# A change to a kernel

A Trainium2 kernel in raw Bass. Each change is traced through the code before it is run; then its result is given, and at the end why.

## The inputs

From the reference program:

~~~python
D_MODEL = 2048
BATCH = 1
SEQ = 256
DEPTH = 1
HEAD_DIM = 128
N_HEADS = D_MODEL // HEAD_DIM
N_HEADS_DIL = (3 * N_HEADS) // 8
N_HEADS_NSA = N_HEADS - N_HEADS_DIL
NSA_KV_GROUPS = 2
NSA_GROUP = N_HEADS_NSA // NSA_KV_GROUPS
N_NSA_BRANCHES = 3
DIL_PAIRS = ((128, 1), (512, 4), (2048, 16))
CMP_BLOCK = 32
CMP_STRIDE = 16
CMP_HIDDEN = 256
SEL_BLOCK = 64
N_SELECT = 16
NSA_WINDOW = 512
D_FF = 5632
ROPE_THETA = 10000.0
QBLK = 128
LN_EPS = 1e-5
NEG = -1e30
FORCE_BONUS = 1e4
D_DIL = N_HEADS_DIL * HEAD_DIM
D_NSA = N_HEADS_NSA * HEAD_DIM
KV_W = NSA_KV_GROUPS * HEAD_DIM
IN_COLS = 3 * D_DIL + D_NSA + 6 * KV_W + N_HEADS_NSA * N_NSA_BRANCHES
kernel_name = "hybrid_dilated_nsa_macaron_deepnorm"
_drawn_inputs = setup_inputs
def setup_inputs(seed: int = 0) -> dict:
    key = jax.random.key(seed)
    ks = jax.random.split(key, 24)
    beta = (8.0 * DEPTH) ** -0.25
    nrm = jax.random.normal
    f32 = jnp.float32
    return {
        "x": nrm(ks[0], (BATCH, SEQ, D_MODEL), f32),
        "positions": jnp.broadcast_to(jnp.arange(SEQ, dtype=jnp.int32), (BATCH, SEQ)),
        "ln1_g": 1.0 + 0.02 * nrm(ks[1], (DEPTH, D_MODEL), f32),
        "ln1_b": 0.02 * nrm(ks[2], (DEPTH, D_MODEL), f32),
        "ffn1_w1": nrm(ks[3], (DEPTH, D_MODEL, D_FF), f32) * D_MODEL ** -0.5,
        "ffn1_w3": nrm(ks[4], (DEPTH, D_MODEL, D_FF), f32) * D_MODEL ** -0.5,
        "ffn1_w2": nrm(ks[5], (DEPTH, D_FF, D_MODEL), f32) * D_FF ** -0.5 * beta,
        "w_in": nrm(ks[6], (DEPTH, D_MODEL, IN_COLS), f32) * D_MODEL ** -0.5,
        "gate_b": 0.1 * nrm(ks[7], (DEPTH, N_HEADS_NSA * N_NSA_BRANCHES), f32),
        "cmp_pe": 0.1 * nrm(ks[8], (DEPTH, 2, CMP_BLOCK, HEAD_DIM), f32),
        "cmp_w1": nrm(ks[9], (DEPTH, 2, CMP_BLOCK * HEAD_DIM, CMP_HIDDEN), f32) * (CMP_BLOCK * HEAD_DIM) ** -0.5,
        "cmp_b1": 0.02 * nrm(ks[10], (DEPTH, 2, CMP_HIDDEN), f32),
        "cmp_w2": nrm(ks[11], (DEPTH, 2, CMP_HIDDEN, HEAD_DIM), f32) * CMP_HIDDEN ** -0.5,
        "cmp_b2": 0.02 * nrm(ks[12], (DEPTH, 2, HEAD_DIM), f32),
        "w_out": nrm(ks[13], (DEPTH, D_MODEL, D_MODEL), f32) * D_MODEL ** -0.5 * beta,
        "ln2_g": 1.0 + 0.02 * nrm(ks[14], (DEPTH, D_MODEL), f32),
        "ln2_b": 0.02 * nrm(ks[15], (DEPTH, D_MODEL), f32),
        "ffn2_w1": nrm(ks[16], (DEPTH, D_MODEL, D_FF), f32) * D_MODEL ** -0.5,
        "ffn2_w3": nrm(ks[17], (DEPTH, D_MODEL, D_FF), f32) * D_MODEL ** -0.5,
        "ffn2_w2": nrm(ks[18], (DEPTH, D_FF, D_MODEL), f32) * D_FF ** -0.5 * beta,
        "ln3_g": 1.0 + 0.02 * nrm(ks[19], (DEPTH, D_MODEL), f32),
        "ln3_b": 0.02 * nrm(ks[20], (DEPTH, D_MODEL), f32),
    }
def setup_inputs(seed=0):
    import zlib
    import numpy as np
    out = dict(_drawn_inputs(seed))
    spreads = {}
    factors = {'ln1_g': 2.674,
     'gate_b': 8.0,
     'cmp_pe': 5.36,
     'cmp_b1': 36.083,
     'cmp_b2': 29.485,
     'ln2_g': 2.756,
     'ln2_b': 2.716,
     'ln3_g': 8.485,
     'ln3_b': 8.364,
     'ln1_b': 4.588}
    for name, (base, spread) in spreads.items():
        noise = np.random.default_rng([zlib.crc32(name.encode()), seed]).standard_normal(out[name].shape)
        drawn = base * np.exp(spread * noise) if base else spread * noise
        out[name] = jnp.asarray(drawn.astype(out[name].dtype))
    for name, factor in factors.items():
        out[name] = (out[name] * factor).astype(out[name].dtype)
    return out
~~~

## The kernel

This version passes the check below. Parts that the changes do not touch are left out, as marked.

~~~python
from contextlib import ExitStack
import concourse.bass as bass
from concourse import mybir
F32 = mybir.dt.float32
F32R = mybir.dt.float32r
I32 = mybir.dt.int32
ALU = mybir.AluOpType
ACT = mybir.ActivationFunctionType
AX = mybir.AxisListType
P = 128
SEQ = 256
NT = SEQ // P
DM = 2048
KT = DM // P
DFF = 5632
FT = DFF // P
HD = 128
N_DIL = 6
N_NSA = 10
KV_GROUPS = 2
NSA_GROUP = N_NSA // KV_GROUPS
N_BRANCH = 3
N_GATE = N_NSA * N_BRANCH
CMP_BLOCK = 32
CMP_STRIDE = 16
CMP_HIDDEN = 256
N_CMP = (SEQ - CMP_BLOCK) // CMP_STRIDE + 1
ROWS_CMP = KV_GROUPS * N_CMP
IN_COLS = 5150
GATE_COL = IN_COLS - N_GATE
SCALE = float(HD) ** -0.5
# ... lines 32 to 34 left out
BN = 512
# ... lines 36 to 54 left out
PROJ_FROM = [3584, 4096, 4608, 2048, 2560, 3072, 0, 512, 1024, 1536]
COL_KC, COL_VC, COL_KS, COL_VS, COL_KW, COL_VW = range(0, 1536, 256)
COL_VA_TAIL, COL_QN, COL_QA, COL_KA, COL_VA = 1536, 1792, 3072, 3840, 4608
# ... lines 58 to 78 stand in the diff
    base = (nc.sbuf_base + 63) // 64 * 64
    def at(name, shape, dt, offset):
        return nc.alloc_sbuf_tensor_at(name, shape, dt, offset=base + offset)
    o = 0
    resid = at("resid", [P, NT, DM], F32, o)
    o += NT * DM * 4
    xT_hi = at("xT_hi", [P, KT, SEQ], F32R, o)
# ... lines 86 to 98 left out
    w_lo = at("w_lo", [P, SPLITS, BK, BN], F32R, o)
    o += SPLITS * BK * BN * 4
    SMALL = o
    silu = at("silu", [P, NT, UP_COLS], F32, o)
    gated = at("gated", [P, NT, UP_COLS], F32, o + 2048)
    turned_f32 = at("turned_f32", [P, 2, BN], F32, o)
    dmask = at("dmask", [P, SEQ], F32, o)
# ... lines 106 to 114 stand in the diff
    o += 512
    vecs = at("vecs", [P, P], F32, o)
    vecsT = at("vecsT", [P, P], F32, o + 512)
    o += 1024
    cos_t = at("cos_t", [P, NT, HD // 2], F32, o)
    sin_t = at("sin_t", [P, NT, HD // 2], F32, o + 512)
# ... lines 121 to 125 left out
    mv = at("mv", [P, NT, 2], F32, o)
    std = at("std", [P, NT], F32, o + 32)
    rstd = at("rstd", [P, NT], F32, o + 64)
# ... lines 129 to 135 left out
    proj = at("proj", [P, NT, PROJ_COLS], F32, o)
    o += NT * PROJ_COLS * 4
    FREE = o
# ... lines 139 to 150 left out
    flat = at("flat", [P, CMP_BLOCK, ROWS_CMP], F32, FREE)
    bc1 = at("bc1", [P, 2, BC], F32, o)
    rt = at("rt", [P, 2, 2, 2, HD // 2], F32, o)
    hid_sum = at("hid_sum", [ROWS_CMP, 2, CMP_HIDDEN], F32, o + 2048)
    gatesT = at("gatesT", [N_GATE, SEQ], F32, o + 4096)
    flat_now_hi = at("flat_now_hi", [P, CMP_K, ROWS_CMP], F32R, FREE + 24576)
    flat_now_lo = at("flat_now_lo", [P, CMP_K, ROWS_CMP], F32R, FREE + 24576 + 1024)
# ... lines 158 to 171 stand in the diff
    cpr = at("cpr", [P, NT, N_NSA, N_CMP], F32, o + 2432)
    cst = at("cst", [P, 4, NT, N_NSA], F32, o + 3648)
    o += 3968
    hidT = at("hidT", [P, 2, 2, ROWS_CMP], F32, o)
    o += 512
    kcT = at("kcT", [P, KV_GROUPS, N_CMP], F32, o)
# ... lines 178 to 186 stand in the diff
    bc2 = at("bc2", [P, 2, BC], F32, LN_BC2)
    pos_i = at("pos_i", [P, NT + 2], I32, HT)
    pos_f = at("pos_f", [P, NT + 2], F32, HT + 32)
    invf_bc = at("invf_bc", [P, HD // 2], F32, HT + 64)
    ang = at("ang", [P, 3, HD // 2], F32, HT + 1024)
    turns = at("turns", [P, 3, HD // 2], F32, HT + 2048)
    red = at("red", [P, 2, 3, HD // 2], F32, HT + 3072)
    b1rows = at("b1rows", [4, P], F32, HT + 5120)
    with ExitStack() as ctx:
        bank = [ctx.enter_context(nc.psum_tensor(f"bank{i}", [P, 512], F32)) for i in range(8)]
        def sem(name):
            return ctx.enter_context(nc.semaphore(name))
        stage_full = [sem(f"stage_full{s}") for s in range(STAGES)]
        hi_ready, lo_ready, block_used = sem("hi_ready"), sem("lo_ready"), sem("block_used")
        x_loaded = [sem(f"x_loaded{q}") for q in range(4)]
        vecs_loaded, pos_loaded = sem("vecs_loaded"), sem("pos_loaded")
        attn_loaded, wg_loaded, bc_loaded = sem("attn_loaded"), sem("wg_loaded"), sem("bc_loaded")
        cstage_full, cw2_loaded, ln3_loaded = sem("cstage_full"), sem("cw2_loaded"), sem("ln3_loaded")
        out_stored = sem("out_stored")
        ident_ready, vecs_turned, vecs_ready = sem("ident_ready"), sem("vecs_turned"), sem("vecs_ready")
        pos_step, red_ready, trig_ready = sem("pos_step"), sem("red_ready"), sem("trig_ready")
        in_turned, in_full, in_hi, in_ready = sem("in_turned"), sem("in_full"), sem("in_hi"), sem("in_ready")
        stat_step, aggr_ready, std_ready, rstd_ready, z_ready = (
            sem("stat_step"), sem("aggr_ready"), sem("std_ready"), sem("rstd_ready"), sem("z_ready"))
        resid_step, resid_ready = sem("resid_step"), sem("resid_ready")
        silu_ready, gated_ready, hid_turned, hT_hi_ready, hT_ready = (
            sem("silu_ready"), sem("gated_ready"), sem("hid_turned"), sem("hT_hi_ready"), sem("hT_ready"))
        down_added, out_added = sem("down_added"), sem("out_added")
        proj_copied_a, proj_copied_v, wg_hi_ready, wg_ready = (
            sem("proj_copied_a"), sem("proj_copied_v"), sem("wg_hi_ready"), sem("wg_ready"))
        gate_summed, gatesT_ready, gates_turned, gates_ready = (
            sem("gate_summed"), sem("gatesT_ready"), sem("gates_turned"), sem("gates_ready"))
        tok_turned, tok_copied, flat_step, flat_ready = (
            sem("tok_turned"), sem("tok_copied"), sem("flat_step"), sem("flat_ready"))
        c_hi_ready, c_lo_ready, c_used, hid_added = (
            sem("c_hi_ready"), sem("c_lo_ready"), sem("c_used"), sem("hid_added"))
        rope_step, roped = sem("rope_step"), sem("roped")
        qk_turned, qk_even, qk_odd = sem("qk_turned"), sem("qk_even"), sem("qk_odd")
        sums_turned, hidT_ready, kvc_summed, kvc_step, kvc_ready = (
            sem("sums_turned"), sem("hidT_ready"), sem("kvc_summed"), sem("kvc_step"), sem("kvc_ready"))
        kc_turned, kcT_ready, cmp_scored, cmp_step, cmp_shifted, cmp_exp, cmp_ready = (
            sem("kc_turned"), sem("kcT_ready"), sem("cmp_scored"), sem("cmp_step"), sem("cmp_shifted"),
            sem("cmp_exp"), sem("cmp_ready"))
# ... lines 230 to 245 stand in the diff
        @block.sync
        def _(sp):
            def slot_free(q, s):
# ... lines 249 to 290 left out
            for q in range(4):
                for t in range(NT):
                    sp.wait_ge(final_ready[t], q + 1)
                    sp.dma_start(out[0, t * P:(t + 1) * P, q * BN:(q + 1) * BN],
                                 resid[:, t, q * BN:(q + 1) * BN]).then_inc(out_stored, 16)
            sp.wait_ge(out_stored, 16 * 4 * NT)
        @block.tensor
        def _(pe):
# ... lines 299 to 302 left out
            def split_block(accs, src, q, s, kt, n, first, last):
                pe.wait_ge(lo_ready, 4 * q + s + 1)
                for k in range(n):
                    for t in range(NT):
                        col = slice(t * P, (t + 1) * P)
                        mm = product(accs[t][:, :], (src[0][:, kt + k, col], src[1][:, kt + k, col]),
# ... lines 309 to 313 left out
            T = bank[4]
            def turn_quarter(n0, q, src_ready):
                src_ready(q)
                for j in (2 * q, 2 * q + 1):
# ... lines 318 to 320 left out
                    for k in range(2):
                        for t in range(NT):
                            mm = pe.transpose(bank[5 + n % 2][:, k * SEQ + t * P:k * SEQ + (t + 1) * P],
                                              resid[:, t, (2 * j + k) * P:(2 * j + k + 1) * P], ident[:, :])
                    mm.then_inc(in_turned, 1)
            def turn_hidden(m):
                pe.wait_ge(gated_ready, m + 1)
                pe.wait_ge(hT_ready, m + 1)
                for f in range(UP_F):
                    for t in range(NT):
                        mm = pe.transpose(T[:, f * SEQ + t * P:f * SEQ + (t + 1) * P],
# ... lines 332 to 351 left out
            def down(q0, m0, d0):
                with pe.Fori(0, DOWN_CHUNKS // 2) as i:
# ... lines 354 to 361 left out
                    pe.wait_ge(down_added, d0 + 2 * i + 2)
# ... lines 363 to 367 left out
            pe.transpose(bank[7][:, P:P + 4], b1rows[:, :], ident[0:4, 0:4]).then_inc(vecs_turned, 1)
# ... lines 369 to 373 left out
            def compress(cb):
                pe.wait_ge(c_lo_ready, cb + 1)
                pe.wait_ge(hid_added, cb + 1)
                for k in range(CMP_K):
                    mm = product(bank[7][0:ROWS_CMP, 0:CMP_HIDDEN], (flat_now_hi[:, k, :], flat_now_lo[:, k, :]),
                                 (c_hi[:, k, :], c_lo[:, k, :]), k == 0, k == CMP_K - 1)
                mm.then_inc(c_used, 1)
            first_chunk(Q_PROJ, KT // 2, lambda q: pe.wait_ge(z_ready, q + 1))
# ... lines 382 to 384 left out
            for a in range(4):
                for t in range(NT):
                    mm = pe.transpose(bank[5 + a // 2][:, (a % 2) * SEQ + t * P:(a % 2) * SEQ + (t + 1) * P],
                                      proj[:, t, a * HD:(a + 1) * HD], ident[:, :])
            mm.then_inc(tok_turned, 1)
            split_block(B, xT, Q_PROJ + 1, 1, BK, BK, False, False)
            pe.wait_ge(wg_ready, 1)
            for k in range(KT):
                mm = product(T[0:N_GATE, 0:SEQ], (wg_hi[:, k, :], wg_lo[:, k, :]),
                             (xT_hi[:, k, :], xT_lo[:, k, :]), k == 0, k == KT - 1)
            mm.then_inc(gate_summed, 1)
# ... lines 396 to 398 left out
            for t in range(NT):
                mm = pe.transpose(T[:, SEQ + t * 32:SEQ + t * 32 + N_GATE], gatesT[:, t * P:(t + 1) * P],
                                  ident[0:N_GATE, 0:N_GATE])
            mm.then_inc(gates_turned, 1)
# ... lines 403 to 410 left out
            for a in range(4):
                mm = pe.transpose(bank[5][:, a * 32:a * 32 + ROWS_CMP],
# ... lines 413 to 471 stand in the diff
                if step == STEP_CMP_OUT:
                    pe.wait_ge(hidT_ready, 4)
                    pe.wait_ge(cw2_loaded, 32)
# ... lines 475 to 497 stand in the diff
                if step >= LAG_PV:
                    values(step - LAG_PV)
            pe.wait_ge(mix_ready, N_DIL + N_NSA)
            with pe.Fori(0, OUT_CHUNKS // 2) as i:
                for j, accs in enumerate((A, B)):
                    if j == 1:
                        pe.wait_ge(out_added, 2 * i + 1)
                    for s in range(STAGES):
                        split_block(accs, xT, Q_OUT + 2 * i + j, s, s * BK, BK, s == 0, s == STAGES - 1)
                pe.wait_ge(out_added, 2 * i + 2)
            first_chunk(Q_UP2, KT, lambda q: pe.wait_ge(z_ready, 4 + q + 1))
# ... lines 509 to 511 left out
        def _(act):
            def hi(q, s):
# ... lines 514 to 516 left out
                act.activation(w_hi[:, s % SPLITS, :, :], stage[:, s, :, :], ACT.Copy).then_inc(hi_ready, 1)
            def full_quarter(n0, q, vec):
                for j in (2 * q, 2 * q + 1):
# ... lines 520 to 527 left out
                    for k in range(2):
                        kt = 2 * j + k
                        a = act.activation(turned_f32[:, n % 2, k * SEQ:(k + 1) * SEQ],
                                           bank[5 + n % 2][:, k * SEQ:(k + 1) * SEQ], ACT.Identity,
                                           scale=vecsT[:, vec + kt:vec + kt + 1],
                                           bias=vecsT[:, vec + KT + kt:vec + KT + kt + 1])
# ... lines 534 to 577 left out
            for a, start in enumerate((0, CMP_BLOCK - CMP_STRIDE)):
                tok = positions[0, start:start + N_CMP * CMP_STRIDE].rearrange("(n c) -> n c", c=CMP_STRIDE)
                col = (0, CMP_STRIDE - 1)[a]
# ... lines 581 to 600 left out
            def compress_hi(i, j):
# ... lines 602 to 605 left out
                act.activation(c_hi[:, :, :], cstage[:, :, :], ACT.Copy).then_inc(c_hi_ready, 1)
# ... lines 607 to 644 left out
            for j in range(2):
                for half in range(2):
# ... lines 647 to 690 stand in the diff
                    hi(Q_OUT + n + b // STAGES, b % STAGES)
            std_of(1)
# ... lines 693 to 698 left out
            for q in range(4):
                piece = resid[:, 1, q * BN:(q + 1) * BN]
                act.activation(piece, piece, ACT.Identity, scale=rstd[:, 1:2], bias=nmr[:, 1:2]
                               ).then_inc(z_ready, 1)
        @block.vector
        def _(dve):
            A, B = bank[0:2], bank[2:4]
            def lo(q, s):
                dve.wait_ge(hi_ready, 4 * q + s + 1)
                dve.tensor_tensor(w_lo[:, s % SPLITS, :, :], stage[:, s, :, :], w_hi[:, s % SPLITS, :, :],
                                  ALU.subtract).then_inc(lo_ready, 1)
            def split_quarter(n0, q):
                for j in (2 * q, 2 * q + 1):
# ... lines 712 to 716 left out
                    dve.tensor_tensor(xT_lo[:, 2 * j:2 * j + 2, :], src, xT_hi[:, 2 * j:2 * j + 2, :],
                                      ALU.subtract).then_inc(in_ready, 1)
            def hidden_lo(m, f):
                dve.wait_ge(hT_hi_ready, m + 1)
                part = (slice(None), bass.ds(f, UP_F), slice(None))
                dve.tensor_tensor(hT_lo[part], bank[4][:, :].rearrange("p (f n) -> p f n", f=UP_F),
                                  hT_hi[part], ALU.subtract).then_inc(hT_ready, 1)
            def first_blocks(q, n0, vec=0, between=()):
# ... lines 725 to 730 stand in the diff
                split_quarter(n0, 2)
                lo(q, 2)
# ... lines 733 to 759 left out
            def add(accs, q_end, n, factor, added):
# ... lines 761 to 766 left out
            def stats(n, added, a0):
                cols = bass.ds(n * BN, BN)
                dve.wait_ge(added, a0 + n + 2)
                for t in range(NT):
                    a = dve.bn_stats(bn[:, t, bass.ds(n, 1), :].rearrange("p a s -> p (a s)"), resid[:, t, cols])
                a.then_inc(stat_step, 1)
            def down_step(q0, n, accs, a0, last=False):
                per = DOWN_BLOCKS // STAGES
# ... lines 775 to 783 stand in the diff
                    a = dve.bn_aggr(mv[:, t, :], bn[:, t, :, :].rearrange("p c s -> p (c s)"))
                a.then_inc(aggr_ready, 1)
                dve.wait_ge(std_ready, l + 1)
# ... lines 787 to 798 stand in the diff
                steps[0] += 1
                dve.wait_ge(pos_step, steps[0])
            for counter in (hT_ready, down_added, out_added):
# ... lines 802 to 833 left out
            def proj_step(p, accs, between=None, cmp=None):
# ... lines 835 to 839 left out
                dve.tensor_copy(proj[:, 1, bass.ds(p * BN, BN)], accs[1][:, :]).then_inc(proj_copied_v, 1)
                if cmp is not None:
# ... lines 842 to 844 left out
                    dve.tensor_tensor(hid_sum[:, j, :], bank[7][0:ROWS_CMP, 0:CMP_HIDDEN], hid_sum[:, j, :],
                                      ALU.add).then_inc(hid_added, 1)
# ... lines 847 to 869 left out
            dve.tensor_copy(gates[:, :, :], bank[4][:, SEQ:SEQ + 64].rearrange("p (t n) -> p t n", n=32)[
                :, :, 0:N_GATE]).then_inc(gates_ready, 1)
# ... lines 872 to 904 stand in the diff
                                  ).then_inc(mix_ready, 1)
            def chain(sem_, count):
# ... lines 907 to 910 left out
                return go
            def compressed_kv():
# ... lines 913 to 919 stand in the diff
                sin = cos_c[0:N_CMP, 1, :].unsqueeze(1).unsqueeze(1).broadcast_to([N_CMP, KV_GROUPS, 2, HD // 2])
                dve.tensor_tensor(crt[:, 0], k, cos, ALU.mult)
                go(dve.tensor_tensor(crt[:, 1], k, sin, ALU.mult))
                dve.tensor_tensor(k[:, :, 0, :], crt[:, 0, :, 0, :], crt[:, 1, :, 1, :], ALU.subtract)
                dve.tensor_tensor(k[:, :, 1, :], crt[:, 0, :, 1, :], crt[:, 1, :, 0, :], ALU.add
# ... lines 925 to 934 stand in the diff
                go(dve.tensor_reduce(cst[:, 0], csc[:, :, :, :], AX.X, ALU.max))
                dve.tensor_tensor(csc[:, :, :, :], csc[:, :, :, :],
                                  cst[:, 0].unsqueeze(3).broadcast_to([P, NT, N_NSA, N_CMP]), ALU.subtract
                                  ).then_inc(cmp_shifted, 1)
            def compressed_softmax_b():
                go = chain(cmp_step, [2])
                dve.wait_ge(cmp_exp, 1)
                for t in range(NT):
                    a = dve.tensor_tensor(cex[:, t], cex[:, t],
                                          cmpm[:, 1, t, :].unsqueeze(1).broadcast_to([P, N_NSA, N_CMP]), ALU.mult)
                go(a)
                go(dve.tensor_reduce(cst[:, 1], cex[:, :, :, :], AX.X, ALU.add))
                go(dve.tensor_scalar(cst[:, 2], cst[:, 1], 1e-30, None, ALU.max))
                go(dve.reciprocal(cst[:, 1], cst[:, 2]))
                go(dve.tensor_tensor(cst[:, 3], cst[:, 1],
                                     gates[:, :, :].rearrange("p t (h b) -> p t h b", b=N_BRANCH)[:, :, :, 0],
                                     ALU.mult))
                dve.tensor_tensor(cpr[:, :, :, :], cex[:, :, :, :],
# ... lines 953 to 979 stand in the diff
                    q = Q_OUT + 2 * i + j
                    lo(q, 2)
# ... lines 982 to 989 stand in the diff
            lo(Q_DOWN2, 1)
            for n in range(DOWN_CHUNKS):
                down_step(Q_DOWN2, n, (A, B)[n % 2], DOWN_CHUNKS, n == DOWN_CHUNKS - 1)
            norm(2, 12)
            dve.reciprocal(rstd[:, :], std[:, :]).then_inc(inv_ready, 1)
            dve.wait_ge(inv_ready, NU + 1)
            dve.scalar_tensor_tensor(out=nmr[:, :], in0=mv[:, :, 0], scalar=-1.0, in1=rstd[:, :],
                                     op0=ALU.mult, op1=ALU.mult).then_inc(rstd_ready, 1)
            dve.wait_ge(ln3_loaded, 32)
            for q in range(4):
                cols = slice(q * BN, (q + 1) * BN)
                piece = resid[:, 0, cols]
                dve.scalar_tensor_tensor(out=piece, in0=piece, scalar=mv[:, 0, 0:1], in1=ln3_g_bc[:, cols],
                                         op0=ALU.subtract, op1=ALU.mult).then_inc(final_step, 1)
                dve.wait_ge(z_ready, 8 + q + 1)
# ... lines 1005 to 1007 left out
                dve.scalar_tensor_tensor(out=piece, in0=piece, scalar=rstd[:, 0:1], in1=ln3_b_bc[:, cols],
                                         op0=ALU.mult, op1=ALU.add).then_inc(final_ready[0], 1)
        @block.gpsimd
        def _(pool):
            pool.memset(eps_t[:, :], EPS)
            pool.memset(ident[:, :], 0.0).then_inc(ident_ready, 1)
# ... lines 1014 to 1020 left out
            def scale_resid(g, b, bc, turned, n_before):
                pool.wait_ge(in_turned, turned)
                for q in range(DM // BC):
# ... lines 1024 to 1030 left out
                    pool.tensor_scalar(bc[:, :, :], bc[:, :, :], ALPHA, None, ALU.mult).then_inc(resid_step, 1)
# ... lines 1032 to 1049 left out
            pool.tensor_tensor(wg_lo[:, :, :], wg[:, :, :], wg_hi[:, :, :], ALU.subtract).then_inc(wg_ready, 1)
# ... lines 1051 to 1074 left out
            for p, col, heads in ROPE_RUNS:
                pool.wait_ge(proj_copied_a, p + 1)
                pool.wait_ge(proj_copied_v, p + 1)
                for t in range(NT):
                    cos = cos_t[:, t, :].unsqueeze(1).unsqueeze(1).broadcast_to([P, 2, 2, HD // 2])
                    sin = sin_t[:, t, :].unsqueeze(1).unsqueeze(1).broadcast_to([P, 2, 2, HD // 2])
                    for h in range(0, heads, 2):
# ... lines 1082 to 1085 left out
                        pool.tensor_tensor(rt[:, 1], v, sin, ALU.mult).then_inc(rope_step, 1)
                        pool.wait_ge(rope_step, 2 * n + 1)
                        pool.tensor_tensor(v[:, :, 0, :], rt[:, 0, :, 0, :], rt[:, 1, :, 1, :], ALU.subtract)
                        pool.tensor_tensor(v[:, :, 1, :], rt[:, 0, :, 1, :], rt[:, 1, :, 0, :], ALU.add
                                           ).then_inc(rope_step, 1)
                        n += 1
                pool.wait_ge(rope_step, 2 * n)
                pool.sem_inc(roped, 1)
            pool.wait_ge(c_used, CMP_BLOCKS + 1)
# ... lines 1095 to 1108 stand in the diff
            pool.dma_start(ln3_g_bc[:, :], ln3_g[0:1, :].broadcast_to([P, DM])).then_inc(ln3_loaded, 16)
            pool.dma_start(ln3_b_bc[:, :], ln3_b[0:1, :].broadcast_to([P, DM])).then_inc(ln3_loaded, 16)
            pool.wait_ge(ln3_loaded, 32)
            for q in range(4):
                piece = resid[:, 1, q * BN:(q + 1) * BN]
# ... lines 1114 to 1118 left out
def _constants():
# ... lines 1120 to 1125 left out
    dil = np.where((d >= 0) & (count > 0), np.log(np.maximum(count, 1)) / SCALE, -1e30).astype(f)
# ... lines 1127 to 1145 left out
~~~

## The check

Each version is built for the chip and then run in the instruction-level simulator with its race detector on. The run must end, and the outputs must be finite and agree with the reference within bounds. A version can fail by a data race, a semaphore race, a deadlock, NaN or inf, wrong values, a read of memory that it has not written, or a refusal by the build. The simulator fills memory that was never written with NaN and refuses most reads of bytes that still belong to an earlier tile.

## Change 1, to the kernel above

~~~diff
--- before.py
+++ after.py
@@ -58,21 +58,28 @@
 PROJ_COLS = PROJ_CHUNKS * BN
 ROPE_RUNS = [(1, COL_KS, 2), (2, COL_KW, 2), (3, COL_QN, 2), (4, 2048, 4), (5, 2560, 4),
              (6, 3072, 4), (7, 3584, 4), (8, 4096, 4)]
-TURNED = [COL_KS, COL_KS + HD, COL_KW, COL_KW + HD] + list(range(COL_QN, COL_VA, HD))
-T_KS, T_KW, T_QN, T_QA, T_KA = 0, 2, 4, 14, 20
+_DIL = [(COL_QA + h * HD, COL_KA + h * HD) for h in range(N_DIL)]
+_NSA_Q = [(COL_QN + h * HD, COL_QN + (h + 1) * HD) for h in range(0, N_NSA, 2)]
+_NSA_K = [(COL_KS, COL_KS + HD), (COL_KW, COL_KW + HD)]
+PAIRS = [_DIL[0], _DIL[1], _DIL[2], _NSA_Q[0], _DIL[3], _NSA_Q[1], _DIL[4], _NSA_Q[2], _DIL[5], _NSA_Q[3],
+         _NSA_Q[4], _NSA_K[0], _NSA_K[1]]
+PAIRS_FIRST = (0, 2)
+PAIRS_AT = {0: (2, 4), 1: (4, 6), 2: (6, 8), 3: (8, 11), 4: (11, 13)}
+T_OF = {col: i for i, col in enumerate(c for pair in PAIRS for c in pair)}
 CMP_K = 8
 CMP_BLOCKS = 2 * CMP_BLOCK // CMP_K
 TWO_PI_1, TWO_PI_2 = 6.28125, 0.0019350051879882812
 TWO_PI_3 = 6.283185307179586 - TWO_PI_1 - TWO_PI_2
 PI = 3.1415925
 MAGIC = 12582912.0
-UNITS = [(h, t, "dil") for h in range(N_DIL) for t in range(NT)]
-UNITS += [(N_DIL + h, t, b) for h in range(N_NSA) for t in range(NT) for b in ("slc", "win")]
+UNITS = [(h, "dil") for h in range(N_DIL)]
+UNITS += [(N_DIL + h, b) for h in range(N_NSA) for b in ("slc", "win")]
 NU = len(UNITS)
 HEAD_LAST = {h: max(u for u in range(NU) if UNITS[u][0] == h) for h in range(N_DIL + N_NSA)}
-LAG_TURN, LAG_PV = 4, 5
-E_RING, MASKED_RING = 6, 3
-STEP_CMP_OUT, STEP_CMP_TURN, STEP_CMP_SCORE = 1, 5, 7
+TRI = 3 * P
+LAG_TURN, LAG_PV, LAG_MIX = 2, 3, 4
+E_RING = 4
+STEP_CMP_OUT, STEP_CMP_TURN, STEP_CMP_SCORE = 1, 3, (4, 5)
 def layer(nc, x, positions, ln1_g, ln1_b, ffn1_w1, ffn1_w3, ffn1_w2, w_in, gate_b, cmp_pe, cmp_w1,
           cmp_b1, cmp_w2, cmp_b2, w_out, ln2_g, ln2_b, ffn2_w1, ffn2_w3, ffn2_w2, ln3_g, ln3_b,
           inv_freq, dil_mask, causal_mask, cmp_mask, out):
@@ -106,9 +113,9 @@
     cmask = at("cmask", [P, SEQ], F32, o + 1024)
     cmpm = at("cmpm", [P, 2, NT, N_CMP], F32, o + 2048)
     gates = at("gates", [P, NT, N_GATE], F32, o + 2304)
-    negmax = at("negmax", [P, NU], F32, o + 2912)
-    rowsum = at("rowsum", [P, NU], F32, o + 3136)
-    rinv = at("rinv", [P, NU], F32, o + 3360)
+    negmax = at("negmax", [P, NU, NT], F32, o + 2912)
+    rowsum = at("rowsum", [P, NU, NT], F32, o + 3136)
+    rinv = at("rinv", [P, NU, NT], F32, o + 3360)
     gate_bT = at("gate_bT", [N_GATE, 1], F32, o + 3584)
     o += 4096
     ident = at("ident", [P, P], F32, o)
@@ -158,14 +165,12 @@
     o += 5120
     assert o <= HT + 2 * FT * SEQ * 4
     o = FREE
-    qkT = at("qkT", [P, len(TURNED), SEQ], F32, o)
-    o += len(TURNED) * SEQ * 4
-    masked = at("masked", [P, MASKED_RING, SEQ], F32, o)
-    o += MASKED_RING * SEQ * 4
-    probs = at("probs", [P, E_RING, SEQ], F32, o)
-    o += E_RING * SEQ * 4
-    probsT = at("probsT", [P, 2, NT, P], F32, o)
-    o += 2048
+    qkT = at("qkT", [P, len(T_OF), SEQ], F32, o)
+    o += len(T_OF) * SEQ * 4
+    probs = at("probs", [P, E_RING, TRI], F32, o)
+    o += E_RING * TRI * 4
+    probsT = at("probsT", [P, 2, TRI], F32, o)
+    o += 2 * TRI * 4
     csc = at("csc", [P, NT, N_NSA, N_CMP], F32, o)
     cex = at("cex", [P, NT, N_NSA, N_CMP], F32, o + 1216)
     crt = at("crt", [N_CMP, 2, KV_GROUPS, 2, HD // 2], F32, o)
@@ -178,9 +183,8 @@
     o += 128
     cw2 = at("cw2", [P, 4, HD], F32, o)
     o += 2048
-    cprT = at("cprT", [N_CMP, 2, P], F32, o)
-    o += 1024
-    assert o <= FREE + 44032 + 2048
+    cprT = at("cprT", [N_CMP, 2, SEQ], F32, o)
+    o += 2048
     kvc = at("kvc", [N_CMP, 4, HD], F32, o)
     b2_bc = at("b2_bc", [N_CMP, 2, HD], F32, FREE + 48128)
     assert o + 2048 <= FREE + 48128
@@ -230,16 +234,17 @@
         scored, masked_ready, exp_ready, inv_ready, probs_ready = (
             sem("scored"), sem("masked_ready"), sem("exp_ready"), sem("inv_ready"),
             sem("probs_ready"))
-        probs_turned, probsT_ready, valued = (
-            sem("probs_turned"), [sem("probsT_ready0"), sem("probsT_ready1")], sem("valued"))
+        probs_turned, probsT_even, probsT_odd, valued = (
+            sem("probs_turned"), sem("probsT_even"), sem("probsT_odd"), sem("valued"))
         mix_hi_ready, mix_ready = sem("mix_hi_ready"), sem("mix_ready")
         final_step, final_g = sem("final_step"), sem("final_g")
         final_ready = [sem("final_ready0"), sem("final_ready1")]
         def flat_rows(i, j):
             return bass.ds(CMP_K * i + j * CMP_BLOCK, CMP_K)
         def taken(u):
-            t = UNITS[u][1]
-            return probsT_ready[t], sum(UNITS[v][1] == t for v in range(u + 1))
+            return (probsT_odd if u % 2 else probsT_even), u // 2 + 1
+        def pair_copied(n):
+            return (qk_odd if n % 2 else qk_even), n // 2 + 1
         block = ctx.enter_context(nc.Block())
         def rows(w, kt, n):
             return w[kt * P:(kt + n) * P, :].rearrange("(k p) n -> p k n", p=P)
@@ -413,59 +418,69 @@
                                   hid_sum[:, a // 2, (a % 2) * P:(a % 2 + 1) * P],
                                   ident[0:ROWS_CMP, 0:ROWS_CMP])
             mm.then_inc(sums_turned, 1)
-            for n in range(len(TURNED) // 2):
-                if n >= 2:
-                    pe.wait_ge(qk_odd if n % 2 else qk_even, n // 2)
-                for a in range(2):
-                    for t in range(NT):
-                        col = TURNED[2 * n + a]
-                        mm = pe.transpose(bank[6 + n % 2][:, a * SEQ + t * P:a * SEQ + (t + 1) * P],
-                                          proj[:, t, col:col + HD], ident[:, :])
-                mm.then_inc(qk_turned, 1)
-            pe.wait_ge(qk_even, 7)
-            pe.wait_ge(qk_odd, 6)
+            def turn_pairs(first, end):
+                for n in range(first, end):
+                    if n >= 2:
+                        pe.wait_ge(*pair_copied(n - 2))
+                    for a in range(2):
+                        for t in range(NT):
+                            col = PAIRS[n][a]
+                            mm = pe.transpose(bank[6 + n % 2][:, a * SEQ + t * P:a * SEQ + (t + 1) * P],
+                                              proj[:, t, col:col + HD], ident[:, :])
+                    mm.then_inc(qk_turned, 1)
+            turn_pairs(*PAIRS_FIRST)
             pe.wait_ge(gates_ready, 1)
             pe.wait_ge(proj_copied_a, PROJ_CHUNKS)
             pe.wait_ge(proj_copied_v, PROJ_CHUNKS)
-            def q_slot(h):
-                return T_QA + h if h < N_DIL else T_QN + h - N_DIL
             def scores(u):
-                h, t, br = UNITS[u]
-                k = {"dil": T_KA + h, "slc": T_KS + (h - N_DIL) // NSA_GROUP,
-                     "win": T_KW + (h - N_DIL) // NSA_GROUP}[br]
+                h, br = UNITS[u]
+                g = (h - N_DIL) // NSA_GROUP
+                q = T_OF[COL_QA + h * HD if br == "dil" else COL_QN + (h - N_DIL) * HD]
+                k = T_OF[{"dil": COL_KA + h * HD, "slc": COL_KS + g * HD, "win": COL_KW + g * HD}[br]]
+                pe.wait_ge(*pair_copied(q // 2))
+                pe.wait_ge(*pair_copied(k // 2))
                 if u >= 2:
-                    pe.wait_ge(masked_ready, u - 1)
-                n = (t + 1) * P
-                pe.matmul(bank[u % 2][:, 0:n], qkT[:, q_slot(h), t * P:(t + 1) * P], qkT[:, k, 0:n],
-                          start=True, stop=True).then_inc(scored, 1)
+                    pe.wait_ge(masked_ready, NT * (u - 1))
+                for t in range(NT):
+                    mm = pe.matmul(bank[u % 2][:, t * P:(2 * t + 1) * P], qkT[:, q, t * P:(t + 1) * P],
+                                   qkT[:, k, 0:(t + 1) * P], start=True, stop=True)
+                mm.then_inc(scored, 1)
             def turn_probs(u):
-                h, t, br = UNITS[u]
+                h, br = UNITS[u]
                 pe.wait_ge(probs_ready, u + 1)
                 if u >= 2:
                     pe.wait_ge(*taken(u - 2))
-                for k in range(t + 1):
-                    mm = pe.transpose(bank[2 + u % 2][:, k * P:(k + 1) * P],
-                                      probs[:, u % E_RING, k * P:(k + 1) * P], ident[:, :])
                 if br == "slc":
-                    pe.wait_ge(cmp_ready, 1)
-                    mm = pe.transpose(bank[2 + u % 2][0:N_CMP, 2 * P:3 * P], cpr[:, t, h - N_DIL, :],
-                                      ident[:, :])
+                    if h == N_DIL:
+                        pe.wait_ge(cmp_ready, 1)
+                        pe.wait_ge(*pair_copied(len(PAIRS) - 1))
+                        pe.wait_ge(*pair_copied(len(PAIRS) - 2))
+                    if h >= N_DIL + 2:
+                        pe.wait_ge(*taken(u - 4))
+                    for t in range(NT):
+                        pe.transpose(bank[6 + h % 2][0:N_CMP, t * P:(t + 1) * P], cpr[:, t, h - N_DIL, :],
+                                     ident[:, :])
+                for a in range(3):
+                    mm = pe.transpose(bank[2 + u % 2][:, a * P:(a + 1) * P],
+                                      probs[:, u % E_RING, a * P:(a + 1) * P], ident[:, :])
                 mm.then_inc(probs_turned, 1)
             def values(u):
-                h, t, br = UNITS[u]
-                if t == 0 and br != "win" and h >= 2:
+                h, br = UNITS[u]
+                if br != "win" and h >= 2:
                     pe.wait_ge(mix_ready, h - 1)
+                if br == "dil" and h == 1:
+                    pe.wait_ge(kcT_ready, 1)
                 pe.wait_ge(*taken(u))
                 g = (h - N_DIL) // NSA_GROUP
-                o = bank[4 + h % 2][:, t * P:(t + 1) * P]
+                o = bank[4 + h % 2]
                 col = {"dil": COL_VA + h * HD if h < 4 else COL_VA_TAIL + (h - 4) * HD,
                        "slc": COL_VS + g * HD, "win": COL_VW + g * HD}[br]
                 if br == "slc":
-                    pe.matmul(o, kvc[:, 2 + g, :], cprT[:, t, :], start=True, stop=False)
-                for k in range(t + 1):
-                    mm = pe.matmul(o, proj[:, k, col:col + HD], probsT[:, u % 2, k, :],
-                                   start=(br == "dil" and k == 0), stop=(br != "slc" and k == t))
-                mm.then_inc(valued, 1)
+                    pe.matmul(o[:, 0:SEQ], kvc[:, 2 + g, :], cprT[:, h % 2, :], start=True, stop=False)
+                pe.matmul(o[:, 0:SEQ], proj[:, 0, col:col + HD], probsT[:, u % 2, 0:SEQ],
+                          start=(br == "dil"), stop=False)
+                pe.matmul(o[:, P:SEQ], proj[:, 1, col:col + HD], probsT[:, u % 2, SEQ:TRI],
+                          start=False, stop=(br != "slc")).then_inc(valued, 1)
             for step in range(NU + LAG_PV):
                 if step < NU:
                     scores(step)
@@ -475,23 +490,27 @@
                     for a in range(4):
                         j, g = a // 2, a % 2
                         for half in range(2):
-                            mm = pe.matmul(bank[6][0:N_CMP, a * HD:(a + 1) * HD],
+                            mm = pe.matmul(bank[5][0:N_CMP, a * HD:(a + 1) * HD],
                                            hidT[:, j, half, g * N_CMP:(g + 1) * N_CMP],
                                            cw2[:, 2 * j + half, :], start=(half == 0), stop=(half == 1))
                     mm.then_inc(kvc_summed, 1)
                 if step == STEP_CMP_TURN:
                     pe.wait_ge(kvc_ready, 1)
                     for g in range(KV_GROUPS):
-                        mm = pe.transpose(bank[7][:, g * N_CMP:(g + 1) * N_CMP], kvc[:, g, :],
+                        mm = pe.transpose(bank[5][:, g * N_CMP:(g + 1) * N_CMP], kvc[:, g, :],
                                           ident[0:N_CMP, 0:N_CMP])
                     mm.then_inc(kc_turned, 1)
-                if step == STEP_CMP_SCORE:
+                if step in PAIRS_AT:
+                    turn_pairs(*PAIRS_AT[step])
+                if step in STEP_CMP_SCORE:
+                    t = STEP_CMP_SCORE.index(step)
                     pe.wait_ge(kcT_ready, 1)
-                    for t in range(NT):
-                        for h in range(N_NSA):
-                            c = (t * N_NSA + h) * N_CMP
-                            mm = pe.matmul(bank[6][:, c:c + N_CMP], qkT[:, T_QN + h, t * P:(t + 1) * P],
-                                           kcT[:, h // NSA_GROUP, :], start=True, stop=True)
+                    pe.wait_ge(*pair_copied(11))
+                    pe.wait_ge(*pair_copied(10))
+                    for h in range(N_NSA):
+                        c = (t * N_NSA + h) * N_CMP
+                        mm = pe.matmul(bank[7][:, c:c + N_CMP], qkT[:, T_OF[COL_QN + h * HD], t * P:(t + 1) * P],
+                                       kcT[:, h // NSA_GROUP, :], start=True, stop=True)
                     mm.then_inc(cmp_scored, 1)
                 if step >= LAG_TURN and step - LAG_TURN < NU:
                     turn_probs(step - LAG_TURN)
@@ -647,44 +666,43 @@
                     a = 2 * j + half
                     act.activation(hidT[:, j, half, :], bank[5][:, a * 32:a * 32 + ROWS_CMP], ACT.Gelu_apprx_tanh,
                                    bias=b1T[:, 2 * j + half:2 * j + half + 1]).then_inc(hidT_ready, 1)
-            for n in range(1, len(TURNED) // 2, 2):
-                act.wait_ge(qk_turned, n + 1)
-                act.activation(qkT[:, 2 * n:2 * n + 2, :], bank[7][:, :].rearrange("p (a n) -> p a n", a=2),
-                               ACT.Copy).then_inc(qk_odd, 1)
+            def copy_pairs(first, end):
+                for n in range(first, end):
+                    if n % 2:
+                        act.wait_ge(qk_turned, n + 1)
+                        act.activation(qkT[:, 2 * n:2 * n + 2, :],
+                                       bank[7][:, :].rearrange("p (a n) -> p a n", a=2), ACT.Copy
+                                       ).then_inc(qk_odd, 1)
             def exps(u):
-                h, t, br = UNITS[u]
-                n = (t + 1) * P
-                act.wait_ge(masked_ready, u + 1)
-                if u >= E_RING:
-                    act.wait_ge(probs_turned, u - E_RING + 1)
-                act.activation(probs[:, u % E_RING, 0:n], masked[:, u % MASKED_RING, 0:n], ACT.Exp,
-                               bias=negmax[:, u:u + 1], scale=-1.0, accum_out=rowsum[:, u:u + 1]
-                               ).then_inc(exp_ready, 1)
+                for t in range(NT):
+                    act.wait_ge(masked_ready, NT * u + t + 1)
+                    e = probs[:, u % E_RING, t * P:(2 * t + 1) * P]
+                    act.activation(e, e, ACT.Exp, bias=negmax[:, u, t:t + 1], scale=-1.0,
+                                   accum_out=rowsum[:, u, t:t + 1]).then_inc(exp_ready, 1)
             def take_turned(u):
-                h, t, br = UNITS[u]
                 act.wait_ge(probs_turned, u + 1)
                 if u >= 2:
                     act.wait_ge(valued, u - 1)
-                if br == "slc":
-                    act.activation(cprT[:, t, :], bank[2 + u % 2][0:N_CMP, 2 * P:3 * P], ACT.Copy)
-                act.activation(probsT[:, u % 2, 0:t + 1, :],
-                               bank[2 + u % 2][:, 0:(t + 1) * P].rearrange("p (k n) -> p k n", n=P), ACT.Copy
-                               ).then_inc(probsT_ready[t], 1)
+                act.activation(probsT[:, u % 2, :], bank[2 + u % 2][:, 0:TRI], ACT.Copy
+                               ).then_inc(probsT_odd, 1)
             def mix_hi(h):
                 act.wait_ge(valued, HEAD_LAST[h] + 1)
                 act.activation(xT_hi[:, h, :], bank[4 + h % 2][:, 0:SEQ], ACT.Copy).then_inc(mix_hi_ready, 1)
-            for step in range(NU + LAG_PV):
+            copy_pairs(*PAIRS_FIRST)
+            for step in range(NU + LAG_MIX):
                 if step < NU:
                     exps(step)
-                if step == STEP_CMP_SCORE + 2:
+                if step in PAIRS_AT:
+                    copy_pairs(*PAIRS_AT[step])
+                if step == STEP_CMP_SCORE[1] + 2:
                     act.wait_ge(cmp_shifted, 1)
                     act.activation(cex[:, :, :, :], csc[:, :, :, :], ACT.Exp, scale=SCALE).then_inc(cmp_exp, 1)
-                if step >= LAG_TURN and step - LAG_TURN < NU and UNITS[step - LAG_TURN][1] == 1:
+                if LAG_TURN <= step < NU + LAG_TURN and (step - LAG_TURN) % 2:
                     take_turned(step - LAG_TURN)
                 if step == NU + 1:
                     hi(Q_OUT, 1)
                 for h in HEAD_LAST:
-                    if HEAD_LAST[h] == step - LAG_PV:
+                    if HEAD_LAST[h] == step - LAG_MIX:
                         mix_hi(h)
             with act.Fori(0, OUT_CHUNKS) as n:
                 for b in range(2, STAGES + 2):
@@ -725,6 +743,9 @@
                 split_quarter(n0, 0)
                 if vec is None:
                     lo(q, 0)
+                else:
+                    normalise(2)
+                    normalise(3)
                 split_quarter(n0, 1)
                 if vec is None:
                     lo(q, 1)
@@ -775,9 +796,14 @@
                 for b in range(2, DOWN_BLOCKS + (not last)):
                     lo(q0 + per * n + b // STAGES, b % STAGES)
                 add(accs, q0 + per * (n + 1), n, 0.5, down_added)
+                stats(n, down_added, a0)
                 if not last:
                     lo(q0 + per * (n + 1), 1)
-                stats(n, down_added, a0)
+            def normalise(q):
+                for t in range(NT):
+                    piece = resid[:, t, q * BN:(q + 1) * BN]
+                    a = dve.tensor_scalar(piece, piece, mv[:, t, 0:1], rstd[:, t:t + 1], ALU.subtract, ALU.mult)
+                a.then_inc(z_ready, 1)
             def norm(l, s_end):
                 dve.wait_ge(stat_step, s_end)
                 for t in range(NT):
@@ -787,12 +813,8 @@
                 if l < 2:
                     dve.reciprocal(rstd[:, :], std[:, :]).then_inc(rstd_ready, 1)
                     dve.wait_ge(rstd_ready, l + 1)
-                    for q in range(4):
-                        for t in range(NT):
-                            piece = resid[:, t, q * BN:(q + 1) * BN]
-                            a = dve.tensor_scalar(piece, piece, mv[:, t, 0:1], rstd[:, t:t + 1],
-                                                  ALU.subtract, ALU.mult)
-                        a.then_inc(z_ready, 1)
+                    normalise(0)
+                    normalise(1)
             steps = [0]
             def step(ins):
                 ins.then_inc(pos_step, 1)
@@ -872,33 +894,35 @@
             with dve.Fori(0, (PROJ_CHUNKS - 2) // 2) as i:
                 proj_step(2 * i + 2, A, None, (i, 0))
                 proj_step(2 * i + 3, B, None, (i, 1))
-            for n in range(0, len(TURNED) // 2, 2):
-                dve.wait_ge(qk_turned, n + 1)
-                dve.tensor_copy(qkT[:, 2 * n:2 * n + 2, :], bank[6][:, :].rearrange("p (a n) -> p a n", a=2)
-                                ).then_inc(qk_even, 1)
+            def copy_pairs(first, end):
+                for n in range(first, end):
+                    if n % 2 == 0:
+                        dve.wait_ge(qk_turned, n + 1)
+                        dve.tensor_copy(qkT[:, 2 * n:2 * n + 2, :],
+                                        bank[6][:, :].rearrange("p (a n) -> p a n", a=2)).then_inc(qk_even, 1)
             def mask_scores(u):
-                h, t, br = UNITS[u]
-                n = (t + 1) * P
+                h, br = UNITS[u]
                 m = dmask if br == "dil" else cmask
+                if u >= E_RING:
+                    dve.wait_ge(probs_turned, u - E_RING + 1)
                 dve.wait_ge(scored, u + 1)
-                if u >= MASKED_RING:
-                    dve.wait_ge(exp_ready, u - MASKED_RING + 1)
-                dve.tensor_tensor_reduce(masked[:, u % MASKED_RING, 0:n], bank[u % 2][:, 0:n], m[:, SEQ - n:SEQ],
-                                         -SCALE, 3e38, ALU.add, ALU.min, negmax[:, u:u + 1]
-                                         ).then_inc(masked_ready, 1)
+                for t in range(NT):
+                    n = (t + 1) * P
+                    dve.tensor_tensor_reduce(probs[:, u % E_RING, t * P:(2 * t + 1) * P],
+                                             bank[u % 2][:, t * P:(2 * t + 1) * P], m[:, SEQ - n:SEQ],
+                                             -SCALE, 3e38, ALU.add, ALU.min, negmax[:, u, t:t + 1]
+                                             ).then_inc(masked_ready, 1)
             def invert(u):
-                dve.wait_ge(exp_ready, u + 1)
-                dve.reciprocal(rinv[:, u:u + 1], rowsum[:, u:u + 1]).then_inc(inv_ready, 1)
+                dve.wait_ge(exp_ready, NT * (u + 1))
+                dve.reciprocal(rinv[:, u, :], rowsum[:, u, :]).then_inc(inv_ready, 1)
             def take_turned(u):
-                h, t, br = UNITS[u]
+                h, br = UNITS[u]
                 dve.wait_ge(probs_turned, u + 1)
                 if u >= 2:
                     dve.wait_ge(valued, u - 1)
                 if br == "slc":
-                    dve.tensor_copy(cprT[:, t, :], bank[2 + u % 2][0:N_CMP, 2 * P:3 * P])
-                dve.tensor_copy(probsT[:, u % 2, 0:t + 1, :],
-                                bank[2 + u % 2][:, 0:(t + 1) * P].rearrange("p (k n) -> p k n", n=P)
-                                ).then_inc(probsT_ready[t], 1)
+                    dve.tensor_copy(cprT[:, h % 2, :], bank[6 + h % 2][0:N_CMP, 0:SEQ])
+                dve.tensor_copy(probsT[:, u % 2, :], bank[2 + u % 2][:, 0:TRI]).then_inc(probsT_even, 1)
             def mix_lo(h):
                 dve.wait_ge(mix_hi_ready, h + 1)
                 dve.tensor_tensor(xT_lo[:, h, :], bank[4 + h % 2][:, 0:SEQ], xT_hi[:, h, :], ALU.subtract
@@ -913,7 +937,7 @@
                 go = chain(kvc_step, [0])
                 dve.wait_ge(kvc_summed, 1)
                 go(dve.tensor_tensor(kvc[:, :, :].rearrange("p (j g) d -> p j g d", j=2),
-                                     bank[6][0:N_CMP, :].rearrange("p (j g d) -> p j g d", j=2, g=2),
+                                     bank[5][0:N_CMP, :].rearrange("p (j g d) -> p j g d", j=2, g=2),
                                      b2_bc[:, :, :].unsqueeze(2).broadcast_to([N_CMP, 2, KV_GROUPS, HD]), ALU.add))
                 k = kvc[:, 0:KV_GROUPS, :].rearrange("p g (x d) -> p g x d", x=2)
                 cos = cos_c[0:N_CMP, 0, :].unsqueeze(1).unsqueeze(1).broadcast_to([N_CMP, KV_GROUPS, 2, HD // 2])
@@ -925,10 +949,10 @@
                                   ).then_inc(kvc_ready, 1)
             def compressed_softmax_a():
                 go = chain(cmp_step, [0])
-                dve.wait_ge(cmp_scored, 1)
+                dve.wait_ge(cmp_scored, NT)
                 for t in range(NT):
                     a = dve.tensor_tensor(
-                        csc[:, t], bank[6][:, t * N_NSA * N_CMP:(t + 1) * N_NSA * N_CMP].rearrange(
+                        csc[:, t], bank[7][:, t * N_NSA * N_CMP:(t + 1) * N_NSA * N_CMP].rearrange(
                             "p (h n) -> p h n", n=N_CMP),
                         cmpm[:, 0, t, :].unsqueeze(1).broadcast_to([P, N_NSA, N_CMP]), ALU.add)
                 go(a)
@@ -953,27 +977,30 @@
                                   cst[:, 3].unsqueeze(3).broadcast_to([P, NT, N_NSA, N_CMP]), ALU.mult
                                   ).then_inc(cmp_ready, 1)
             dve.wait_ge(attn_loaded, 16 * 4)
-            for s in range(NU + LAG_PV):
+            copy_pairs(*PAIRS_FIRST)
+            for s in range(NU + LAG_MIX):
                 if s < NU:
                     mask_scores(s)
-                if s == STEP_CMP_OUT + 2:
+                if s in PAIRS_AT:
+                    copy_pairs(*PAIRS_AT[s])
+                if s == STEP_CMP_OUT + 1:
                     compressed_kv()
-                if s == STEP_CMP_TURN + 1:
+                if s == STEP_CMP_TURN:
                     dve.wait_ge(kc_turned, 1)
-                    dve.tensor_copy(kcT[:, :, :], bank[7][:, 0:ROWS_CMP].rearrange("p (g n) -> p g n", g=KV_GROUPS)
+                    dve.tensor_copy(kcT[:, :, :], bank[5][:, 0:ROWS_CMP].rearrange("p (g n) -> p g n", g=KV_GROUPS)
                                     ).then_inc(kcT_ready, 1)
-                if s == STEP_CMP_SCORE + 1:
+                if s == STEP_CMP_SCORE[1] + 1:
                     compressed_softmax_a()
-                if s == STEP_CMP_SCORE + 3:
-                    compressed_softmax_b()
                 if 1 <= s <= NU:
                     invert(s - 1)
-                if s >= LAG_TURN and s - LAG_TURN < NU and UNITS[s - LAG_TURN][1] == 0:
+                if s == STEP_CMP_SCORE[1] + 2:
+                    compressed_softmax_b()
+                if LAG_TURN <= s < NU + LAG_TURN and (s - LAG_TURN) % 2 == 0:
                     take_turned(s - LAG_TURN)
                 if s == NU + 1:
                     lo(Q_OUT, 1)
                 for h in HEAD_LAST:
-                    if HEAD_LAST[h] == s - LAG_PV:
+                    if HEAD_LAST[h] == s - LAG_MIX:
                         mix_lo(h)
             with dve.Fori(0, OUT_CHUNKS // 2) as i:
                 for j, accs in enumerate((A, B)):
@@ -982,8 +1009,8 @@
                     lo(q, 3)
                     lo(q + 1, 0)
                     add(accs, q + 1, 2 * i + j, 1.0, out_added)
+                    stats(2 * i + j, out_added, 0)
                     lo(q + 1, 1)
-                    stats(2 * i + j, out_added, 0)
             norm(1, 8)
             first_blocks(Q_UP2, KT)
             up(Q_UP2, UP_CHUNKS, 3)
@@ -1095,14 +1122,15 @@
             pool.dma_start(cw2[:, :, :], cmp_w2[0].rearrange("j (h p) d -> p (j h) d", p=P)).then_inc(cw2_loaded, 16)
             pool.dma_start(b2_bc[:, :, :], cmp_b2[0:1].broadcast_to([N_CMP, 2, HD])).then_inc(cw2_loaded, 16)
             pool.wait_ge(gates_ready, 1)
-            for u, (h, t, br) in enumerate(UNITS):
-                e = probs[:, u % E_RING, 0:(t + 1) * P]
+            for u, (h, br) in enumerate(UNITS):
                 pool.wait_ge(inv_ready, u + 1)
-                if br == "dil":
-                    w = pool.tensor_scalar(e, e, rinv[:, u:u + 1], None, ALU.mult)
-                else:
-                    c = (h - N_DIL) * N_BRANCH + (1 if br == "slc" else 2)
-                    w = pool.tensor_scalar(e, e, rinv[:, u:u + 1], gates[:, t, c:c + 1], ALU.mult, ALU.mult)
+                for t in range(NT):
+                    e = probs[:, u % E_RING, t * P:(2 * t + 1) * P]
+                    if br == "dil":
+                        w = pool.tensor_scalar(e, e, rinv[:, u, t:t + 1], None, ALU.mult)
+                    else:
+                        c = (h - N_DIL) * N_BRANCH + (1 if br == "slc" else 2)
+                        w = pool.tensor_scalar(e, e, rinv[:, u, t:t + 1], gates[:, t, c:c + 1], ALU.mult, ALU.mult)
                 w.then_inc(probs_ready, 1)
             scale_resid(ln2_g, ln2_b, bc2, 3 * KT // 2, DM // BC)
             pool.wait_ge(block_used, 4 * Q_DOWN2)
~~~

### Trace

1. Hunks in order.
- Constants: `PAIRS` (13 pairs), `T_OF`, `PAIRS_AT`, NU = 26 units of both token tiles, lags 2/3/4, `E_RING` 4.
- `negmax`, `rowsum`, `rinv` become [P, 26, 2].
- `masked` goes; `probs` [P,4,384], `probsT` [P,2,384], `cprT` [15,2,256].
- Semaphores `probsT_even`/`probsT_odd`; helpers `taken`, `pair_copied`.
- PE: `turn_pairs` moves into the step loop, the waits `qk_even` 7 and `qk_odd` 6 go; new `scores`, `turn_probs` (cpr into bank 6/7), `values`.
- PE: kvc sums and kc turn move to bank 5, compressed scores to bank 7.
- ACT: `copy_pairs`, in-place `exps`, odd `take_turned`, `mix_hi` at lag 4.
- DVE: `normalise` split, `stats` before `lo`, `copy_pairs`, `mask_scores` into `probs`, even `take_turned`, banks, schedule.
- Pool: scaling per t.

2. Space. Each statistic is 26·2·4 = 208 B, pitch 224. From FREE: 26624 + 6144 + 3072 + 3968 + 512 + 128 + 2048 + 2048 = 44544; plus 2048 = 46592 ≤ 48128, so the assert holds. `cw2` moves from 41472 to 40448; the lines placing the compress staging are left out.

3. `T_OF`. Pair n holds slots 2n, 2n+1. Dil head 0 is pair 0, head 2 pair 2, head 3 pair 4, head 5 pair 8; NSA queries are pairs 3, 5, 7, 9, 10; KS is 11, KW 12. `pair_copied(11)` is `qk_odd` ≥ 6, `pair_copied(12)` is `qk_even` ≥ 7, equal to the old totals. `scores(2)` needs pair 2 (turned at step 0), `scores(5)` pair 8 (step 3), `scores(6)` pairs 3 and 11 (step 4). Every pair is turned a step earlier.

4. Bank 5, first reuse. Old lines put `sums_turned` transposes in bank 5, read by ACT into `hidT`. The step 1 sums follow `pe.wait_ge(hidT_ready, 4)`, which closes that read. DVE reads them after `kvc_summed`; the step 3 transposes follow `kvc_ready`. DVE copies `kcT` at s = 3; `values(1)` at step 4 writes bank 5 after `pe.wait_ge(kcT_ready, 1)`. Groups a = 0..3 finish one after another, so no start clears an open group.

5. Bank 7. Do the compressed scores at step 4 overwrite pair 11 before ACT copies it? `pair_copied(11)` precedes them. Pair 12 goes to bank 6. DVE reads bank 7 at s = 6 after `cmp_scored` ≥ 2. The next write is `turn_probs(8)` (h = 7, bank 7), in PE order after `turn_probs(6)`, which waits `cmp_ready`, raised downstream of that read. Bank 6 at `turn_probs(6)` waits pairs 12 and 11 copied. For h = 8, u = 10, `taken(6)` is `probsT_even` ≥ 4, raised by the DVE copy behind the `cprT` copy; slc units are u = 6, 8, …, 24, all even, so DVE always takes them. The `cprT` copy carries no increment of its own; the Trainium skill, PSUM page, states VectorE's queue is strict FIFO, and the increment sits on the engine instruction behind it.

6. Cycle through steps 0–4? PE step 0: `scores(0)`, pair 2 waits DVE's first copy, pair 3 ACT's first copy. DVE s0: `mask_scores(0)`, copy 2. ACT s0: `exps(0)`, copy 3. PE step 1: pair 4 waits copy 2, pair 5 copy 3. PE step 2: pairs 6, 7, then `turn_probs(0)` needs invert(0) at DVE s1, done after copy 4. DVE s2: mask(2), copy 6, `compressed_kv`, invert(1), take(0). PE step 3: `kvc_ready`, pair 8, pair 9 (copy 7, ACT s2), pair 10 waits copy 8. DVE s3: mask(3), copy 8, then copy 10, fed in turn. ACT s3: exps(3), copy 9, take(1) needs `turn_probs(1)`, issued after pair 10. PE step 4: pair 11 needs copy 9, pair 12 copy 10; compressed scores need copy 11. ACT s4 runs `exps(4)` first, needing mask(4), which needs `probs_turned` ≥ 1 and `scores(4)`, both issued. The chain advances.

7. Steps 5–8 and `mix_ready`. `values(2)` at PE step 5 waits `mix_ready` ≥ 1: ACT `mix_hi(0)` at s4 needs `valued` ≥ 1 (PE step 3); DVE `mix_lo(0)` at s4 follows take(2), needing `turn_probs(2)` at step 4. `values(3)` at step 6 needs `mix_lo(1)` at DVE s5, available. DVE s6 softmax_a needs step 5 scores. ACT s7: exps(7), then `cex`; DVE s7: mask(7), invert(6), softmax_b waits `cmp_exp`, fed by ACT s7. ACT s6 ends with `mix_hi(2)` needing `valued` ≥ 3 (step 5). PE step 8 `turn_probs(6)` gets `cmp_ready`. Last: step 28 `values(25)`, `mix_hi(15)` at step 29 < 30; `mix_ready` reaches 16. `hi(Q_OUT, 1)` at step 27 depends on left-out lines.

8. `probs` ring. Mask(u) waits `probs_turned` ≥ u−3, so slot u%4 has been read by PE, which itself waited for Pool's scaling. `exps` waits `masked_ready` ≥ 2u+t+1; ranges 0:128 and 128:384 are disjoint. Invert waits `exp_ready` ≥ 2(u+1); Pool waits `inv_ready` ≥ u+1. `scores(u)` waits 2(u−1), both masks of u−2: for u = 2 that is 2. `inv_ready` totals 26, so the tail wait NU+1 = 27 fits.

9. Values. `probsT` 0:128 is keys 0 × queries 0, 128:256 keys 0 × queries 1, 256:384 keys 1 × queries 1. The first matmul covers o[0:256] with keys 0; the second adds keys 1 into o[128:256], bits set by the first. Dil starts on the first matmul, slc on the `cprT` one over 0:256, win accumulates. `cprT[h%2]` is rewritten at u+4 after `valued` ≥ u+3, past its reader. `take_turned` waits `valued` ≥ u−1 before rewriting `probsT[u%2]`. The Trainium skill, TensorE page, states matmuls end in program order, so one increment covers the group.

10. `qkT` aliases `flat` (0–3840) and `flat_now` (24576–26560). Pair 0's copy follows `qk_turned`, after `sums_turned` and all compress matmuls on PE; the slot order changed but the span did not, and copies come no earlier than before.

11. `normalise`. Quarters 0, 1 fall in `norm`, quarters 2, 3 after `split_quarter(n0, 0)`, which needs only `z_ready` ≥ 1. Counts stay 4 per norm, in order. After `norm(1, 8)` the call is `first_blocks(Q_UP2, KT)` with default `vec=0`; `vec is None` is false, so the `else` runs. The calls for the x input and projection are left out; the `vec is None` test marks the un-normed input. `rstd` reads follow `rstd_ready`.

12. `stats` before `lo`. It waits `added` ≥ a0+n+2, the add just issued on DVE (n+1 plus the priming increment that `pe.wait_ge(out_added, 2 * i + 2)` also counts). No PE dependence enters, so `lo(q+1, 1)` is only delayed.

13. Weighing. No fault was traced. The riskiest new access is `turn_probs` writing bank 7 after pair and compressed-score use, closed by `pe.wait_ge(cmp_ready, 1)` and `taken(u - 4)`. Residual risk lies in left-out aliasing and in how the detector treats indirect ordering. The version is forecast to pass.

Verdict before the run: it passes the check (chance of passing: 66 in 100).

### Result

The version passed the check.

## Why change 1 passed

A near version failed with a data race:

~~~text
PsumBankConflict: PSUM bank conflict (core 0): DVE READ(bank0) and the earlier PE WRITE(bank0) both use PSUM bank 0, partitions 0-31, and nothing orders them: the earlier instruction is PE instruction #4546 and engine DVE is only synchronized with PE instructions through #4545.
Prior Instruction I-2543 :  PE Matmult out=[dt.float32@bank0_set+128:[[512, 128], [1, 256]]] in=[dt.float32@qkT_101_set+256:[[6656, 128], [1, 256]], dt.float32@qkT_101_set+128:[[6656, 128], [1, 128]]] start_tensor_calc=True stop_tensor_calc=True tile_size=(128, 128) tile_position=(0, 0)  update:S[scored]++1
[cut]
~~~

From that version to this one:

~~~diff
--- before.py
+++ after.py
@@ -443,6 +443,7 @@
                     pe.wait_ge(masked_ready, NT * (u - 1))
                 for t in range(NT):
-                    pe.matmul(bank[u % 2][:, t * P:(2 * t + 1) * P], qkT[:, q, t * P:(t + 1) * P],
-                              qkT[:, k, 0:(t + 1) * P], start=True, stop=True).then_inc(scored, 1)
+                    mm = pe.matmul(bank[u % 2][:, t * P:(2 * t + 1) * P], qkT[:, q, t * P:(t + 1) * P],
+                                   qkT[:, k, 0:(t + 1) * P], start=True, stop=True)
+                mm.then_inc(scored, 1)
             def turn_probs(u):
                 h, br = UNITS[u]
@@ -478,5 +479,5 @@
                     pe.matmul(o[:, 0:SEQ], kvc[:, 2 + g, :], cprT[:, h % 2, :], start=True, stop=False)
                 pe.matmul(o[:, 0:SEQ], proj[:, 0, col:col + HD], probsT[:, u % 2, 0:SEQ],
-                          start=(br == "dil"), stop=(br != "slc"))
+                          start=(br == "dil"), stop=False)
                 pe.matmul(o[:, P:SEQ], proj[:, 1, col:col + HD], probsT[:, u % 2, SEQ:TRI],
                           start=False, stop=(br != "slc")).then_inc(valued, 1)
@@ -905,7 +906,7 @@
                 if u >= E_RING:
                     dve.wait_ge(probs_turned, u - E_RING + 1)
+                dve.wait_ge(scored, u + 1)
                 for t in range(NT):
                     n = (t + 1) * P
-                    dve.wait_ge(scored, NT * u + t + 1)
                     dve.tensor_tensor_reduce(probs[:, u % E_RING, t * P:(2 * t + 1) * P],
                                              bank[u % 2][:, t * P:(2 * t + 1) * P], m[:, SEQ - n:SEQ],
~~~

The tightest place is the score bank. `scores(u)` now writes both token tiles into one bank: t = 0 into columns 0:128 and t = 1 into 128:384 of `bank[u % 2]`. The columns are disjoint, but the Trainium skill, PSUM page, says two engines in the same bank and quadrant collide whatever the address, so the guard must be by bank.

The near version put `.then_inc(scored, 1)` on each matmul and waited `dve.wait_ge(scored, NT * u + t + 1)`. For u = 0, t = 0 that is 1, met after the first matmul, so DVE could read columns 0:128 while PE wrote 128:384. The message shows this: the prior instruction I-2543 writes `bank0_set+128`, 256 columns, which is the t = 1 matmul, PE #4546, and DVE is synchronized only through #4545. Message and skill page agree; by that page it raises `PSUM_COLLISION` on the chip (not run).

This version increments once, `mm.then_inc(scored, 1)`, on the last matmul, and `dve.wait_ge(scored, u + 1)` precedes both reads. The Trainium skill, TensorE page, states matmuls end in program order, so the one increment covers both. The next write to that bank waits `masked_ready` ≥ `NT * (u - 1)`. Before change 1 a unit held one matmul per bank, so its own increment sufficed.

The trace in hindsight. One figure is false: step 2 says `cw2` moves from 41472, but the old lines put it at 26624 + 3072 + 6144 + 2048 + 3968 + 512 + 128 = 42496 from FREE; the new offset 40448 and the assert are right, so nothing else rests on it. The trace never examined the place that the near version broke: step 8 closes only the reverse direction on banks 0 and 1, `masked_ready` ≥ 2(u−1), and no step quotes `mm.then_inc(scored, 1)` or `dve.wait_ge(scored, u + 1)` or asks whether DVE reads the bank while the second matmul writes it. Steps 4 to 8 carried the forecast; step 13 ranked bank 7 riskiest. Steps 2, 7, 10, 11 and 12 rested on left-out lines: compress staging, `hi(Q_OUT, 1)`, `first_blocks` calls, `add` and the priming increment; "marks the un-normed input" in step 11 was a guess. The pass settles the aliasing and indirect-ordering doubts for the simulator, nothing for the chip.

To carry over. When a change packs several matmul outputs into disjoint columns of one PSUM bank and quadrant, check that the other engine's first read waits until the last matmul into it that does not itself wait for that read has completed, for example on an increment attached to that matmul or to a later matmul or transpose, not on a per-slice count that is met earlier.
